# A change to a kernel

A Trainium2 kernel in raw Bass for eight cores. Each change is traced through the code before it is run; then its result is given, and at the end why.

## The inputs

From the reference program:

~~~python
D_MODEL = 1024
BATCH = 8
SEQ = 2048
DEPTH = 1
DEC_BATCH = 128
DEC_SEQ = 8
PAST_LEN = 16384
PAGE_SIZE = 128
MIX_DIM = D_MODEL
CONV_DIM = MIX_DIM // 2
CONV_HEADS = 8
CONV_W = 3
POOL_DIM = MIX_DIM - CONV_DIM
POOL_WINDOWS = (2, 4, 8, 16)
POOL_GROUPS = len(POOL_WINDOWS)
POOL_GDIM = POOL_DIM // POOL_GROUPS
POOL_HIST = max(POOL_WINDOWS) - 1
IN_DIM = 3 * CONV_DIM + POOL_DIM
D_FF = 2816
EPS = 1e-6
kernel_name = "hybrid_conv_pool_macaron_decode_step"
def setup_inputs(seed: int = 0) -> dict:
    key = jax.random.key(seed)
    ks = jax.random.split(key, 24)
    f = jnp.float32
    nrm = lambda k, shape, s: jax.random.normal(k, shape, f) * s
    return {
        "x_prompt": nrm(ks[0], (BATCH, SEQ, D_MODEL), 1.0),
        "x_sample": nrm(ks[1], (DEC_BATCH, DEC_SEQ, D_MODEL), 1.0),
        "state_conv": nrm(ks[2], (DEC_BATCH, CONV_W - 1, CONV_DIM), 0.5),
        "state_pool": nrm(ks[3], (DEC_BATCH, POOL_HIST, POOL_DIM), 1.0),
        "norm_ffn1": 1.0 + nrm(ks[4], (D_MODEL,), 0.05),
        "ffn1_gate": nrm(ks[5], (D_MODEL, D_FF), D_MODEL ** -0.5),
        "ffn1_up": nrm(ks[6], (D_MODEL, D_FF), D_MODEL ** -0.5),
        "ffn1_down": nrm(ks[7], (D_FF, D_MODEL), D_FF ** -0.5),
        "norm_mix": 1.0 + nrm(ks[8], (D_MODEL,), 0.05),
        "w_in": nrm(ks[9], (D_MODEL, IN_DIM), D_MODEL ** -0.5),
        "conv_w": nrm(ks[10], (CONV_W, CONV_DIM), CONV_W ** -0.5),
        "pool_w": nrm(ks[11], (POOL_GROUPS, POOL_GDIM, POOL_GDIM), POOL_GDIM ** -0.5),
        "pool_scale": 1.0 + nrm(ks[12], (POOL_DIM,), 0.05),
        "w_out": nrm(ks[13], (MIX_DIM, D_MODEL), MIX_DIM ** -0.5),
        "norm_ffn2": 1.0 + nrm(ks[14], (D_MODEL,), 0.05),
        "ffn2_gate": nrm(ks[15], (D_MODEL, D_FF), D_MODEL ** -0.5),
        "ffn2_up": nrm(ks[16], (D_MODEL, D_FF), D_MODEL ** -0.5),
        "ffn2_down": nrm(ks[17], (D_FF, D_MODEL), D_FF ** -0.5),
        "norm_final": 1.0 + nrm(ks[18], (D_MODEL,), 0.05),
    }
~~~

## The kernel

This version passes the check below. Parts that the changes do not touch are left out, as marked.

~~~python
import numpy as np
import concourse.bass as bass
import concourse.mybir as mybir
from concourse.bass_utils import run_bass_kernel_spmd
F32 = mybir.dt.float32
BF16 = mybir.dt.bfloat16
ALU = mybir.AluOpType
AF = mybir.ActivationFunctionType
NCORES = 8
D = 1024
DFF = 2816
KC = 8
TP = 2048
TS = 128
NT = 17
NTOK = TP + TS
SSEQ = 16
ST = 8
CONVD = 512
POOLD = 512
EPS = 1e-6
WINDOWS = (2, 4, 8, 16)
BLOCKS = {1: [[0, 1, 2, 3], [4, 5, 6, 7], [8, 9, 10, 11], [12, 13, 14, 15], [16, 17, 18], [19, 20, 21]],
          2: [[0, 1], [2, 3, 4, 5], [6, 7, 8, 9], [10, 11, 12, 13], [14, 15, 16, 17], [18, 19, 20, 21]]}
NRING = 6
NHP = 4
NFILL = 60
FILL_GAP = 250
ISSUE_GAP = 60
RATE = 285
FIRST_CUTS = [[((0, 1), (1, 2), (2, 3), (3, 4)), ((0, 2), (2, 3), (3, 4)), ((0, 2), (2, 4)), ((0, 2), (2, 4))],
              [((0, 1), (1, 2), (2, 4)), ((0, 2), (2, 4)), ((0, 2), (2, 4)), ((0, 2), (2, 4))]]
PE_TILES = 10
SAME_ENG_SYNC = True
MM = {512: 216, 256: 109, 128: 56}
class Op:
    __slots__ = ("eng", "fn", "deps", "eidx", "sig", "sem", "val", "dma", "waits", "gidx", "extra_waits",
                 "cost", "nbytes", "done", "chain", "lazy", "stop", "idle")
class Prog:
    ENGS = ("pe", "act", "dve", "pool", "sp")
    LAT = {"pe": 260, "act": 140, "dve": 150, "pool": 200, "sp": 100}
    def __init__(self):
        self.order = []
        self.byeng = {e: [] for e in self.ENGS}
        self.res = {}
    def op(self, eng, fn, reads=(), writes=(), dma=False, after=(), c=100, nbytes=0, chain=False, lazy=False, stop=False, idle=0):
        o = Op()
        o.lazy, o.stop = lazy, stop
        o.idle = FILL_GAP if lazy else idle
        o.chain = chain
        o.eng, o.fn, o.dma, o.sig = eng, fn, dma, False
        o.sem = None
        o.val = 0
        o.cost = c
        o.nbytes = nbytes
        o.extra_waits = []
        deps = set()
        for r in reads:
            st = self.res.get(r)
            if st is not None and st[0] is not None:
                deps.add(st[0])
        for w in writes:
            st = self.res.get(w)
            if st is not None:
                if st[0] is not None:
                    deps.add(st[0])
                deps.update(st[1])
        for r in reads:
            st = self.res.setdefault(r, [None, []])
            st[1].append(o)
        for w in writes:
            self.res[w] = [o, []]
        deps.update(after)
        deps.discard(o)
        o.deps = deps
        o.gidx = len(self.order)
        self.order.append(o)
        self.byeng[eng].append(o)
        return o
    def alias(self, new_ids, old_ids):
        acc = []
        for r in old_ids:
            st = self.res.get(r)
            if st is None:
                continue
            if st[0] is not None:
                acc.append(st[0])
            acc.extend(st[1])
        for n in new_ids:
            st = self.res.setdefault(n, [None, []])
            st[1].extend(acc)
    def schedule(self):
        users = {o: [] for o in self.order}
        left = {}
        for o in self.order:
            left[o] = len(o.deps)
            for d in o.deps:
                users[d].append(o)
        issued = {o: [] for o in self.order}
        last = {}
        for o in self.order:
            if o.chain:
                if o.eng in last:
                    issued[last[o.eng]].append(o)
                    left[o] += 1
                last[o.eng] = o
        ready = {e: [] for e in self.ENGS}
        at = {}
        for o in self.order:
            if not left[o]:
                at[o] = 0.0
                ready[o.eng].append(o)
        free = {e: 0.0 for e in self.ENGS}
        line = 0.0
        out = {e: [] for e in self.ENGS}
        todo = len(self.order)
        def release(o, us, w):
            for u in us:
                left[u] -= 1
                at[u] = max(at.get(u, 0.0), w + (self.LAT[u.eng] if (u.eng != o.eng or o.dma) else 30))
                if not left[u]:
                    ready[u.eng].append(u)
        while todo:
            t, _, o = min(((max(free[e], at[o]) + o.idle, o.gidx, o)
                           for e in self.ENGS for o in ready[e]), key=lambda z: z[:2])
            e = o.eng
            ready[e].remove(o)
            out[e].append(o)
            free[e] = t + o.cost
            todo -= 1
            if o.stop:
                idle = [z for z in ready["pe"] if z.lazy]
                todo -= len(idle)
                for z in idle:
                    ready["pe"].remove(z)
                    self.order.remove(z)
            release(o, issued[o], free[e] - 30)
            o.done = free[e]
            if o.dma:
                small = o.nbytes < 10000
                line = line if small else max(line, free[e] + (1500 if e == "pool" else 700)) + o.nbytes / RATE
                o.done = free[e] + 2200 if small else line + 1300
            release(o, users[o], o.done)
        self.byeng = out
        return max(o.done for o in self.order)
    def finalize(self, nc, sems, dma_sems):
        for e in self.ENGS:
            for i, o in enumerate(self.byeng[e]):
                o.eidx = i
        for o in self.order:
            best = {}
            dmadeps = []
            for d in o.deps:
                if d.dma:
                    dmadeps.append(d)
                    continue
                if (not o.dma) and d.eng == o.eng and (o.eng == "pe" or not SAME_ENG_SYNC):
                    continue
                cur = best.get(d.eng)
                if cur is None or d.eidx > cur.eidx:
                    best[d.eng] = d
            o.waits = list(best.values()) + sorted(dmadeps, key=lambda d: d.gidx)
            for d in o.waits:
                d.sig = True
        cnt = {e: 0 for e in self.ENGS}
        dcnt = {e: 0 for e in self.ENGS}
        duse = {}
        for e in self.ENGS:
            for o in self.byeng[e]:
                if o.dma:
                    pool = dma_sems[e]
                    s = pool[dcnt[e] % len(pool)]
                    dcnt[e] += 1
                    prev = duse.get(s, 0)
                    if prev:
                        o.extra_waits.append((s, prev))
                    o.sem = s
                    o.val = prev + 16
                    duse[s] = o.val
                    o.sig = True
                elif o.sig:
                    cnt[e] += 1
                    o.sem = sems[e]
                    o.val = cnt[e]
    def emit_engine(self, e, eng):
        waited = {}
        for o in self.byeng[e]:
            ws = [(d.sem, d.val) for d in o.waits] + o.extra_waits
            for (s, v) in ws:
                if waited.get(s, 0) < v:
                    eng.wait_ge(s, v)
                    waited[s] = v
            ins = o.fn(eng)
            if o.sig and ins is not None:
                ins.then_inc(o.sem, 16 if o.dma else 1)
def act_c(n):
    return 165 + int(0.85 * n)
def dve_c(n):
    return 155 + int(1.045 * n)
def build_nc():
    nc = bass.Bass("TRN2", target_bir_lowering=False)
    P = Prog()
    def din(name, shape):
        return nc.dram_tensor(name, list(shape), F32, kind="ExternalInput").ap()
    def dout(name, shape):
        return nc.dram_tensor(name, list(shape), F32, kind="ExternalOutput").ap()
# ... lines 207 to 230 left out
    xres = nc.alloc_sbuf_tensor("xres", [128, NT, D], F32)
    hT = nc.alloc_sbuf_tensor("hT", [128, KC, NTOK], BF16)
    ring = nc.alloc_sbuf_tensor("ring", [128, NRING, 4096], BF16)
    SCR = nc.alloc_sbuf_tensor("scr", [128, 4096], F32)
    hp = nc.alloc_sbuf_tensor("hp", [128, NHP, D], BF16)
    junk = nc.alloc_sbuf_tensor("junk", [128, D], BF16)
    gbc = nc.alloc_sbuf_tensor("gbc", [128, 2, D], F32)
    wsum = nc.alloc_sbuf_tensor("wsum", [128, 4, 256], F32)
    idb = nc.alloc_sbuf_tensor("idb", [128, 128], BF16)
    stt = nc.alloc_sbuf_tensor("stt", [128, 32], F32)
    ones = SCR[0:1, 3424:3552]
    grow = wsum[0:1, :, :].rearrange("p a b -> p (a b)")
    nhalf = nc.alloc_sbuf_tensor("nhalf", [128, 1], F32)
    idf = SCR[:, 3552:3680]
    deps_t = nc.alloc_sbuf_tensor("deps_t", [128, 1], F32)
    cw = nc.alloc_sbuf_tensor("cw", [128, 16], F32)
    rc = nc.alloc_sbuf_tensor("rc", [128, 16], F32)
    poolw = nc.alloc_sbuf_tensor("poolw", [128, 4, 128], F32)
    poolb = SCR[:, 3296:3552].bitcast(BF16).rearrange("p (g t) -> p g t", g=4)
    pext = nc.alloc_sbuf_tensor("pext", [128, 4, 16 + 256], F32)
    vexts = nc.alloc_sbuf_tensor("vexts", [128, 4, SSEQ * 10], F32)
    pexts = nc.alloc_sbuf_tensor("pexts", [128, 4, SSEQ * 23], F32)
# ... lines 253 to 261 left out
    vext = nc.alloc_sbuf_tensor("vext", [128, 2, 258], F32)
    vhalo = nc.alloc_sbuf_tensor("vhalo", [128, 4, 2], F32)
    Bsb2 = nc.alloc_sbuf_tensor("Bsb2", [128, 256], F32)
    tbuf2 = nc.alloc_sbuf_tensor("tbuf2", [128, 256], F32)
    FFN_SCR_IDS = [("aT", b, j, q) for b in range(2) for j in range(4) for q in range(4)] + [("sg", 0), ("sg", 1)]
    MIX_SCR_IDS = [("mixT", b, c) for b in range(2) for c in range(8)] + [("Csb",), ("Bsb",), ("tbuf",), ("Sa",), ("Sb",)]
    ps = [nc.alloc_psum_tensor("ps%d" % b, [128, 512], F32) for b in range(8)]
    def ring_gu(s):
        return ring[:, s, :].rearrange("p (j k f) -> p j k f", j=4, k=8)
    def ring_dn(s):
        return ring[:, s, :].rearrange("p (j d) -> p j d", j=4)
    P.op("pool", lambda e: e.iota(iot[:, :], [[1, 128]], base=0, channel_multiplier=-1,
                                  allow_small_or_imprecise_dtypes=True), writes=[("iot",)], c=250)
    P.op("dve", lambda e: e.tensor_single_scalar(out=idf[:, :], in_=iot[:, :], scalar=0.0, op=ALU.is_equal),
         reads=[("iot",)], writes=[("idf",)], c=230)
    ident = P.op("dve", lambda e: e.tensor_copy(out=idb[:, :], in_=idf[:, :]), reads=[("idf",)], writes=[("idb",)], c=230)
    P.op("pool", lambda e: e.memset(nhalf[:, :], -0.5), writes=[("nhalf",)], c=90)
    P.op("pool", lambda e: e.memset(deps_t[:, :], EPS), writes=[("deps_t",)], c=90)
    P.op("pool", lambda e: e.iota(rc[:, :], [[1, 16]], base=1, channel_multiplier=0,
                                  allow_small_or_imprecise_dtypes=True), writes=[("rc",)], c=150)
    P.op("dve", lambda e: e.reciprocal(out=rc[:, :], in_=rc[:, :]), reads=[("rc",)], writes=[("rc",)], c=240)
    P.op("act", lambda e: e.activation(out=stt[:, 31:32], in_=nhalf[:, :], func=AF.Silu),
         reads=[("nhalf",)], writes=[("warm",)], c=1500)
    def warm_up(e):
        ins = None
        for _ in range(4):
            ins = e.matmul(ps[5][:, 0:128], lhsT=idb[:, :], rhs=idb[:, :], start=True, stop=True)
        return ins
    ffn_w = {1: (ffn1_gate, ffn1_up, ffn1_down), 2: (ffn2_gate, ffn2_up, ffn2_down)}
    ffn_slots = {}
    mix_slots = {}
    def load_unit(W, c0, nb, slot, off=0, after=()):
        src = W[c0:c0 + nb].rearrange("j p f -> p j f")
        dst = ring[:, slot, off * 1024:(off + nb) * 1024].rearrange("p (j f) -> p j f", j=nb)
        return P.op("pool", lambda e: e.dma_start(out=dst, in_=src), dma=True,
                    writes=[("ring", slot, off + jj) for jj in range(nb)],
                    after=after, c=600 if nb == 1 else 900, nbytes=nb * 128 * 4096, chain=True,
                    idle=ISSUE_GAP if nb == 1 else 0)
    def load_ffn_part(f, b, pch, slot, off=0, after=()):
        blk = BLOCKS[f][b]
        op = load_unit(ffn_w[f]["gud".index(pch)], blk[0], len(blk), slot, off, after)
        ffn_slots[(f, b, pch)] = (slot, off)
        return op
    def load_ffn_block(f, b, slots, after=()):
        return [load_ffn_part(f, b, pch, slot, 0, after) for pch, slot in zip("gud", slots)][-1]
    def load_mix_units(names, after=()):
        for i, nm in enumerate(("C", "u", "B", "p", "o1", "o0")):
            if nm in names:
                mix_slots[nm] = i
                if nm in ("C", "u", "B", "p"):
                    load_unit(w_in, {"B": 0, "C": 1, "u": 2, "p": 3}[nm] * 4, 4, i, 0, after)
                else:
                    load_unit(w_out, int(nm[1]) * 4, 4, i, 0, after)
    first_ops = {}
    def load_first(pch, jj, after=()):
        i = "gud".index(pch)
        ffn_slots[(1, 0, pch)] = (i, 0)
        first_ops[(pch, jj)] = load_unit(ffn_w[1][i], jj, 1, i, jj, after)
    xload = {}
    def load_x(tt, after=(), eng="sp"):
        src = xp[tt * 128:(tt + 1) * 128, :] if tt < 16 else xs[:, :]
        xload[tt] = P.op(eng, lambda e: e.dma_start(out=xres[:, tt, :], in_=src),
                         writes=[("x", tt, 0), ("x", tt, 1)], dma=True, after=after, c=420 if eng == "sp" else 600, nbytes=128 * 4096, chain=True,
                         idle=0 if eng == "sp" else ISSUE_GAP)
    def load_gbc(i, g_ap):
        P.op("sp", lambda e: e.dma_start(out=gbc[:, i, :], in_=g_ap.partition_broadcast(128)),
             writes=[("gbc", i)], dma=True, c=420, nbytes=128 * 4096, chain=True)
    hp_cnt = [0]
    hp_of = {}
    g_of = [0]
    def stat(k, j):
        return stt[:, k * 4 + j:k * 4 + j + 1]
    def nA1(tt, after=()):
        k = hp_cnt[0] % NHP
        hp_cnt[0] += 1
        hp_of[tt] = k
        P.op("act", lambda e: e.activation(out=junk[:, :], in_=xres[:, tt, :], func=AF.Square,
                                           scale=float(D) ** -0.5, accum_out=stat(k, 0)),
             reads=[("x", tt, 0), ("x", tt, 1)], writes=[("st", k), ("junk",)], c=1250, after=after)
    def nA2(tt):
        k = hp_of[tt]
        P.op("pool", lambda e: e.tensor_tensor(out=stat(k, 1), in0=stat(k, 0), in1=deps_t[:, :], op=ALU.add),
             reads=[("st", k), ("deps_t",)], writes=[("st", k)], c=290)
        P.op("pool", lambda e: e.tensor_tensor(out=stat(k, 2), in0=stat(k, 1), in1=nhalf[:, :], op=ALU.pow),
             reads=[("st", k), ("nhalf",)], writes=[("st", k)], c=600)
    def nA3(tt, gi):
        k = hp_of[tt]
        P.op("dve", lambda e: e.scalar_tensor_tensor(out=hp[:, k, :], in0=xres[:, tt, :], scalar=stat(k, 2),
                                                     in1=gbc[:, gi, :], op0=ALU.mult, op1=ALU.mult),
             reads=[("x", tt, 0), ("x", tt, 1), ("st", k), ("gbc", gi)], writes=[("hp", k)], c=1290)
    last_t = [None]
    def norm_B(tt):
        k = hp_of[tt]
        def transpose_dma(e):
            return e.dma_start_transpose(out=hT[:, :, tt * 128:(tt + 1) * 128], in_=hp[:, k, :])
        last_t[0] = P.op("sp", transpose_dma, reads=[("hp", k)], writes=[("hT", tt)], dma=True, c=1240, nbytes=262144)
    tb_cnt = [0]
    def norm_B_pe(tt):
        k = hp_of[tt]
        bank = (7, 6)[tb_cnt[0] % 2]
        tb_cnt[0] += 1
        pst = ps[bank][:, :].bitcast(BF16)
        def pe_fn(e):
            ins = None
            for kc in range(KC):
                ins = e.transpose(out=pst[:, kc * 128:(kc + 1) * 128], in_=hp[:, k, kc * 128:(kc + 1) * 128],
                                  identity=idb[:, :])
            return ins
        P.op("pe", pe_fn, reads=[("hp", k), ("idb",)], writes=[("ps", bank)], c=700)
        src = pst.rearrange("p (a b) -> p a b", a=KC)
        dst = hT[:, :, tt * 128:(tt + 1) * 128]
        if tb_cnt[0] % 2 == 1 or tt >= 4:
            P.op("act", lambda e: e.activation(out=dst, in_=src, func=AF.Copy),
                 reads=[("ps", bank)], writes=[("hT", tt)], c=1030)
        else:
            P.op("dve", lambda e: e.tensor_copy(out=dst, in_=src),
                 reads=[("ps", bank)], writes=[("hT", tt)], c=1230)
    def norm(tt, gi, pe=False):
        nA1(tt)
        nA2(tt)
        nA3(tt, gi)
        (norm_B_pe if pe else norm_B)(tt)
    load_x(0)
    P.op("act", lambda e: e.dma_start(out=grow[:, :], in_=norm_ffn1.rearrange("(o d) -> o d", o=1)),
         writes=[("grow",)], dma=True, c=420, nbytes=4096)
    P.op("pool", lambda e: e.memset(ones[:, :], 1.0), writes=[("ones",)], c=90)
    load_x(1)
    load_x(2)
    for h in range(2):
        P.op("pe", lambda e, h=h: e.matmul(ps[6 + h][:, 0:512], lhsT=ones[:, :], rhs=grow[:, h * 512:(h + 1) * 512],
                                           start=True, stop=True),
             reads=[("ones",), ("grow",)], writes=[("ps", 6 + h)], c=1890)
        P.op("dve", lambda e, h=h: e.tensor_copy(out=gbc[:, 0, h * 512:(h + 1) * 512], in_=ps[6 + h][:, 0:512]),
             reads=[("ps", 6 + h)], writes=[("gbc", 0)], c=690)
    load_first("g", 0, after=(ident,))
    load_first("u", 0)
    load_x(3, eng="pool")
    for tt in range(4):
        norm(tt, 0, pe=True)
    load_first("g", 1)
    load_first("u", 1)
    load_x(4, eng="pool")
    load_first("g", 2)
    load_first("u", 2)
    load_x(5, eng="pool")
    load_first("g", 3)
    load_first("u", 3)
    load_x(6, eng="pool")
    load_x(7, eng="pool")
    load_first("d", 0, after=(xload[3],))
    load_first("d", 1, after=(xload[3],))
    load_first("d", 2, after=(xload[3],))
    load_first("d", 3, after=(xload[3],))
    load_x(8, after=(first_ops[("d",0)],))
    for tt in range(9, NT):
        load_x(tt)
    for i in range(NFILL):
        P.op("pe", warm_up, reads=[("idb",)], c=4 * (107 if i < 4 else 56), lazy=True)
    def load_late(gate):
        P.op("sp", lambda e: e.dma_start(out=cw[:, :], in_=chan[:, :]), writes=[("cw",)], dma=True, c=420, nbytes=8192, chain=True, after=(gate,))
        load_gbc(1, norm_mix)
        P.op("sp", lambda e: e.dma_start(out=pexts[:, :, :], in_=spl_d.rearrange("p (g e) -> p g e", g=4)),
             writes=[("pexts", gi) for gi in range(4)], dma=True, c=420, nbytes=750000, chain=True)
        P.op("sp", lambda e: e.dma_start(out=vexts[:, :, :], in_=sc_d.rearrange("p (g e) -> p g e", g=4)),
             writes=[("vexts", gi) for gi in range(4)], dma=True, c=420, nbytes=330000, chain=True)
        P.op("sp", lambda e: e.dma_start(out=poolw[:, :, :], in_=pool_w.rearrange("p (g d) -> p g d", g=4)),
             writes=[("poolw",)], dma=True, c=900, nbytes=262144, after=(gate,))
    def merge(a, b):
        out = []
        na, nb_ = len(a), len(b)
        ia = ib = 0
        while ia < na or ib < nb_:
            if ib >= nb_ or (ia < na and ia * nb_ <= ib * na):
                out.append(a[ia])
                ia += 1
            else:
                out.append(b[ib])
                ib += 1
        return out
    FG = [(g * 512, 512, [4 * g + i for i in range(4)]) for g in range(4)] + [(TP, TS, [16])]
    FGL = [(0, 512, [0, 1, 2, 3]), (512, 512, [4, 5, 6, 7]), (1024, 512, [8, 9, 10, 11]),
# ... lines 443 to 448 left out
    def ffn_GU_ops(f, b, grp, buf, off=0, hold=99):
# ... lines 450 to 453 left out
        for jj in range(len(blk)):
            def emit(jj=jj):
                c = gu_cnt[0]
                gu_cnt[0] += 1
                gb, ub, sk = c % 2, 2 + c % 2, c % 2
                hreads = [("hT", tt) for tt in tiles]
                def mk(slot, bank):
                    def pe_fn(e):
                        ins = None
                        for kc in range(KC):
                            ins = e.matmul(ps[bank][:, 0:N], lhsT=ring_gu(slot[0])[:, slot[1] + jj, kc, :],
                                           rhs=hT[:, kc, tok0:tok0 + N], start=(kc == 0), stop=(kc == KC - 1))
                        return ins
                    return pe_fn
                aids = [("aT", buf, jj, q) for q in range(off // 128, (off + N) // 128)]
                P.op("pe", mk(gs, gb), reads=[("ring", gs[0], gs[1] + jj)] + hreads,
                     writes=[("ps", gb)], c=8 * MM[N], after=(d_last[0],) if jj >= hold else ())
                P.op("pe", mk(us, ub), reads=[("ring", us[0], us[1] + jj)] + hreads,
                     writes=[("ps", ub)], c=8 * MM[N])
                silu[0] = P.op("act", lambda e: e.activation(out=sg[:, sk, 0:N], in_=ps[gb][:, 0:N], func=AF.Silu),
                     reads=[("ps", gb)], writes=[("sg", sk)], c=act_c(N))
                prod[0] = P.op("dve", lambda e: e.tensor_tensor(out=aT[:, buf, jj, off:off + N], in0=sg[:, sk, 0:N],
                                                      in1=ps[ub][:, 0:N], op=ALU.mult),
                     reads=[("sg", sk), ("ps", ub)], writes=aids, c=dve_c(N))
            outl.append(emit)
        return outl
    def ffn_D_ops(f, b, grp, buf):
# ... lines 481 to 484 left out
        for ti, tt in enumerate(tiles):
            for dh in range(2):
                def emit(ti=ti, tt=tt, dh=dh):
                    db = 4 + d_cnt[0] % (3 if (f, b) == (1, 0) else 4)
                    d_cnt[0] += 1
                    def pe_fn(e):
                        ins = None
                        for jj in range(nb):
                            ins = e.matmul(ps[db][:, 0:512], lhsT=aT[:, buf, jj, ti * 128:(ti + 1) * 128],
                                           rhs=ring_dn(ds)[:, do + jj, dh * 512:(dh + 1) * 512],
                                           start=(jj == 0), stop=(jj == nb - 1))
                        return ins
                    d_last[0] = P.op("pe", pe_fn, reads=[("ring", ds, do + jj) for jj in range(nb)] + [("aT", buf, jj, ti) for jj in range(nb)],
                         writes=[("ps", db)], c=nb * 216, stop=(f, b) == (1, 0))
                    xs_ = xres[:, tt, dh * 512:(dh + 1) * 512]
                    P.op("dve", lambda e: e.scalar_tensor_tensor(out=xs_, in0=ps[db][:, 0:512], scalar=0.5,
                                                                 in1=xs_, op0=ALU.mult, op1=ALU.add),
                         reads=[("ps", db), ("x", tt, dh)], writes=[("x", tt, dh)], c=690)
                outl.append(emit)
        return outl
    def interleave(a, b):
        na, nb_ = len(a), len(b)
        ia = ib = 0
        while ia < na or ib < nb_:
            if ia < na:
                a[ia]()
                ia += 1
            while ib < nb_ and (ia >= na or ib * na < ia * nb_):
                b[ib]()
                ib += 1
    def run_ffn(f, groups, last_groups, pre, post, block_start, last=None):
# ... lines 516 to 518 left out
        for idx, (b, i, g) in enumerate(items):
            for fn_ in pre.get((b, i), []):
                fn_()
            if f == 1 and b == 0 and i < 2:
                cuts = FIRST_CUTS[i]
                gu = [ffn_GU_ops(f, b, (g[0] + lo * 128, (hi - lo) * 128, g[2][lo:hi]), idx % 2, lo * 128)[jj]
                      for jj in range(len(BLOCKS[1][0])) for lo, hi in cuts[jj]]
            else:
                gu = ffn_GU_ops(f, b, g, idx % 2, hold=2 if last is not None and idx == len(items) - 1 else 99)
            dd = ffn_D_ops(f, *prev) if prev is not None else []
            if last is not None and idx == len(items) - 1:
                for u in gu[:2] + dd + gu[2:]:
                    u()
# ... lines 532 to 545 left out
    MIX_ORDER = [0, 1, 2, 3, 4, 5, 6, 8, 7]
    cv_cnt = [0]
    def psh(h):
        return ps[h][:, 0:256]
    def mix_geom(g):
        if g == 8:
            return dict(sample=True, tok0=TP, N=TS, tiles=[16], S=SSEQ, T=ST, Hp=15)
        return dict(sample=False, tok0=g * 256, N=256, tiles=[2 * g, 2 * g + 1], S=1, T=256, Hp=16)
    last_win = [None]
    def win_mm(G, nm, col, h):
        slot = mix_slots[nm]
        N, tok0 = G["N"], G["tok0"]
        def pe_fn(e):
            ins = None
            for kc in range(KC):
                ins = e.matmul(psh(h)[:, 0:N], lhsT=ring_gu(slot)[:, col, kc, :],
                               rhs=hT[:, kc, tok0:tok0 + N], start=(kc == 0), stop=(kc == KC - 1))
            return ins
        last_win[0] = P.op("pe", pe_fn, reads=[("ring", slot, col)] + [("hT", tt) for tt in G["tiles"]], writes=[("ps", h)],
             c=8 * MM[N])
    pool_ctx = {}
    def mix_pool_win(g, after=()):
        G = mix_geom(g)
        sample, N, S, T, Hp = G["sample"], G["N"], G["S"], G["T"], G["Hp"]
        def v3(ap):
            return ap.rearrange("p (s t) -> p s t", s=S)
        PB = (4, 7)
# ... lines 573 to 575 left out
            def pe_fn(e, pr=pr, bank=bank, slot=slot):
                ins = None
                for gi in (2 * pr, 2 * pr + 1):
                    for kc in range(KC):
                        ins = e.matmul(ps[bank][:, (gi % 2) * 256:(gi % 2) * 256 + N],
                                       lhsT=ring_gu(slot)[:, gi, kc, :],
                                       rhs=hT[:, kc, G["tok0"]:G["tok0"] + N], start=(kc == 0), stop=(kc == KC - 1))
                return ins
# ... lines 584 to 586 left out
        for gi in range(4):
# ... lines 588 to 598 left out
            L = Hp + T
# ... lines 600 to 626 left out
    def mix_pool_fin(g):
        G = mix_geom(g)
        mb = MIX_ORDER.index(g) % 2
        sample, N, S, T, Hp = G["sample"], G["N"], G["S"], G["T"], G["Hp"]
        def v3(ap):
            return ap.rearrange("p (s t) -> p s t", s=S)
        for gi in range(4):
# ... lines 634 to 651 left out
    def mix_conv(g, i):
        G = mix_geom(g)
        sample, N, S, T = G["sample"], G["N"], G["S"], G["T"]
        mb = MIX_ORDER.index(g) % 2
        Hc = 2
        def v3(ap):
            return ap.rearrange("p (s t) -> p s t", s=S)
# ... lines 659 to 678 left out
        win_mm(G, "B", i, hC)
        P.op("act", lambda e, hA=hA: e.activation(out=Csb[:, 0:N], in_=psh(hA)[:, 0:N], func=AF.Copy),
             reads=[("ps", hA)], writes=[("Csb",)], c=act_c(N))
        P.op("dve", lambda e, ve=ve, hB=hB: e.tensor_tensor(out=ve[:, :, Hc:Hc + T], in0=v3(Csb[:, 0:N]),
                                                            in1=v3(psh(hB)[:, 0:N]), op=ALU.mult),
             reads=[("Csb",), ("ps", hB), vid], writes=[vid], c=dve_c(N))
        P.op("act", lambda e, hC=hC, Bb=Bb: e.activation(out=Bb[:, 0:N], in_=psh(hC)[:, 0:N], func=AF.Copy),
             reads=[("ps", hC)], writes=[Bid], c=act_c(N))
        P.op("act", lambda e, ve=ve, i=i, tb=tb: e.activation(out=v3(tb[:, 0:N]), in_=ve[:, :, 2:2 + T], func=AF.Copy,
                                                              scale=cw[:, i * 3 + 2:i * 3 + 3]),
             reads=[vid, ("cw",)], writes=[tid], c=act_c(N) + 110)
        for k in (1, 0):
            P.op("dve", lambda e, ve=ve, i=i, k=k, tb=tb: e.scalar_tensor_tensor(
                out=v3(tb[:, 0:N]), in0=ve[:, :, k:k + T], scalar=cw[:, i * 3 + k:i * 3 + k + 1],
                in1=v3(tb[:, 0:N]), op0=ALU.mult, op1=ALU.add),
                reads=[vid, ("cw",), tid], writes=[tid], c=560)
        P.op("dve", lambda e, i=i, tb=tb, Bb=Bb: e.tensor_tensor(out=mixT[:, mb, i, 0:N], in0=tb[:, 0:N],
                                                                 in1=Bb[:, 0:N], op=ALU.mult),
             reads=[tid, Bid], writes=[("mixT", mb, i)], c=535)
        if not sample:
            P.op("act", lambda e, ve=ve, i=i: e.activation(out=vhalo[:, i, :], in_=ve[:, 0, T:T + 2], func=AF.Copy),
                 reads=[vid], writes=[hid], c=190)
    def fold_scale():
        for gi in range(4):
            P.op("act", lambda e, gi=gi: e.activation(out=poolb[:, gi, :], in_=poolw[:, gi, :], func=AF.Copy,
                                                      scale=cw[:, 12 + gi:13 + gi]),
                 reads=[("poolw",), ("cw",)], writes=[("poolb", gi)], c=act_c(128) + 90)
    def fold_pool(gi):
        slot = mix_slots["o1"]
        for dh in range(2):
            P.op("pe", lambda e, dh=dh: e.matmul(
                ps[5 + dh][:, 0:512], lhsT=poolb[:, gi, :], rhs=ring_dn(slot)[:, gi, dh * 512:(dh + 1) * 512],
                start=True, stop=True),
                reads=[("poolb", gi), ("ring", slot, gi)], writes=[("ps", 5 + dh)], c=216, after=(last_win[0],))
        for dh in range(2):
            P.op("act", lambda e, dh=dh: e.activation(
                out=ring_dn(slot)[:, gi, dh * 512:(dh + 1) * 512], in_=ps[5 + dh][:, 0:512], func=AF.Copy),
                reads=[("ps", 5 + dh)], writes=[("ring", slot, gi)], c=act_c(512))
    def mix_wout(g, after=()):
        G = mix_geom(g)
        mb = MIX_ORDER.index(g) % 2
        for ti, tt in enumerate(G["tiles"]):
            for dh in range(2):
                ob = (5, 6, 4, 7)[2 * ti + dh]
                def pe_fn(e, ti=ti, dh=dh, ob=ob):
                    ins = None
                    for c in range(8):
                        slot = mix_slots["o%d" % (c // 4)]
                        ins = e.matmul(ps[ob][:, 0:512], lhsT=mixT[:, mb, c, ti * 128:(ti + 1) * 128],
                                       rhs=ring_dn(slot)[:, c % 4, dh * 512:(dh + 1) * 512],
                                       start=(c == 0), stop=(c == 7))
                    return ins
                P.op("pe", pe_fn, reads=[("ring", mix_slots["o%d" % h], j) for h in range(2) for j in range(4)] +
                     [("mixT", mb, c) for c in range(8)], writes=[("ps", ob)], c=8 * 216, after=after)
                xs_ = xres[:, tt, dh * 512:(dh + 1) * 512]
                P.op("dve", lambda e, xs_=xs_, ob=ob: e.tensor_tensor(out=xs_, in0=ps[ob][:, 0:512], in1=xs_,
                                                                      op=ALU.add),
                     reads=[("ps", ob), ("x", tt, dh)], writes=[("x", tt, dh)], c=690)
    out_dmas = []
    def state_out(dst, src, ids):
        out_dmas.append(P.op("sp", lambda e: e.dma_start(out=dst, in_=src), reads=ids, dma=True, c=420, nbytes=100000))
    def finish_tile(tt):
        nA1(tt, (silu[0],) if tt == 15 else ())
        if tt in (13, 14, 15):
# ... lines 743 to 747 left out
            for q in range(2):
                P.op("dve" if tt == 15 else "pool", lambda e, q=q: e.tensor_tensor(
                    out=buf[:, q * 512:(q + 1) * 512], in0=xres[:, tt, q * 512:(q + 1) * 512],
                    in1=gbc[:, 1, q * 512:(q + 1) * 512], op=ALU.mult),
                    reads=[("x", tt, q), ("gbc", 1)], writes=[("xs", i, q)], c=690 if tt == 15 else 1280,
                    after=(prod[0],) if tt == 15 and q else ())
        nA2(tt)
        if tt != 15:
            finish_out(tt)
    def finish_out(tt, after=()):
        k = hp_of[tt]
        if tt in (13, 14, 15):
            i = tt % 2
            buf = gbc[:, 0, :] if i == 0 else wsum[:, :, :].rearrange("p a b -> p (a b)")
            if tt == 15:
                P.op("dve", lambda e: e.tensor_scalar(out=xres[:, tt, :], in0=buf, scalar1=stat(k, 2), scalar2=None, op0=ALU.mult),
                     reads=[("st", k), ("xs", i, 0), ("xs", i, 1)], writes=[("x", tt, 0), ("x", tt, 1)], c=620, after=after)
            else:
                P.op("act", lambda e: e.activation(out=xres[:, tt, :], in_=buf, func=AF.Copy, scale=stat(k, 2)),
                     reads=[("st", k), ("xs", i, 0), ("xs", i, 1)], writes=[("x", tt, 0), ("x", tt, 1)], c=1050, after=after)
        else:
            P.op("dve", lambda e: e.scalar_tensor_tensor(out=xres[:, tt, :], in0=xres[:, tt, :], scalar=stat(k, 2),
                                                         in1=gbc[:, 1, :], op0=ALU.mult, op1=ALU.mult),
                 reads=[("st", k), ("gbc", 1)], writes=[("x", tt, 0), ("x", tt, 1)], c=1290, after=after)
        dst = yp[tt * 128:(tt + 1) * 128, :] if tt < 16 else ys[:, :]
        out_dmas.append(P.op("sp", lambda e: e.dma_start(out=dst, in_=xres[:, tt, :]),
                             reads=[("x", tt, 0), ("x", tt, 1)], dma=True, c=420, nbytes=128 * 4096))
    def finish_last(f, b, grp, buf):
        nb = len(BLOCKS[f][b])
        tt = grp[2][0]
# ... lines 778 to 783 left out
        def part(e, c0, n, bank, jjs):
            ins = None
            for jj in jjs:
                ins = e.matmul(ps[bank][:, 0:n], lhsT=aT[:, buf, jj, 0:128], rhs=ring_dn(ds)[:, do + jj, c0:c0 + n],
                               start=(jj == 0), stop=(jj == nb - 1))
            return ins
        def down(c0, n, bank, jjs, after):
            return P.op("pe", lambda e: part(e, c0, n, bank, jjs), reads=[("ring", ds, do + jj) for jj in jjs] +
                        [("aT", buf, jj, 0) for jj in jjs], writes=[("ps", bank)], after=after, c=len(jjs) * MM[n])
        early = [down(c0, n, bank, range(0, nb - 2), ()) for c0, n, bank in pieces]
        before = tuple(early)
        for i, (c0, n, bank) in enumerate(pieces):
            before = (down(c0, n, bank, range(nb - 2, nb), before),)
            xs_ = xres[:, tt, c0:c0 + n]
            evicts.append(P.op("dve", lambda e, xs_=xs_, n=n, bank=bank: e.scalar_tensor_tensor(
                out=xs_, in0=ps[bank][:, 0:n], scalar=0.5, in1=xs_, op0=ALU.mult, op1=ALU.add),
                reads=[("ps", bank), ("xl", i)], writes=[("xl", i)], c=dve_c(n)))
            if i != 1:
                j, c1 = i // 2, 512 * (i // 2)
                square = P.op("act", lambda e, j=j, c1=c1: e.activation(out=junk[:, 0:512], in_=xres[:, tt, c1:c1 + 512], func=AF.Square,
                                                               scale=float(D) ** -0.5, accum_out=st[:, j:j + 1]),
                     reads=[("xl", i), ("xl", (0, 0, 1)[i])], writes=[("sl", j), ("junk",)], c=act_c(512) + 190)
        finish_out(15, (evicts[-1],))
        P.op("dve", lambda e: e.tensor_tensor(out=gbc[:, 0, 512:1024], in0=xres[:, tt, 512:1024],
                                              in1=gbc[:, 1, 512:1024], op=ALU.mult),
             reads=[("xl", 1), ("xl", 2), ("gbc", 1)], writes=[("xg", 1)], c=535)
        P.op("dve", lambda e: e.scalar_tensor_tensor(out=st[:, 4:5], in0=st[:, 0:1], scalar=EPS, in1=st[:, 1:2],
                                                     op0=ALU.add, op1=ALU.add),
             reads=[("sl", 0), ("sl", 1)], writes=[("sl", 4)], c=100)
        P.op("pool", lambda e: e.tensor_tensor(out=st[:, 6:7], in0=st[:, 4:5], in1=nhalf[:, :], op=ALU.pow),
             reads=[("sl", 4), ("nhalf",)], writes=[("sl", 6)], c=600)
        P.op("dve", lambda e: e.scalar_tensor_tensor(out=xres[:, tt, 0:512], in0=xres[:, tt, 0:512], scalar=st[:, 6:7],
                                                     in1=gbc[:, 1, 0:512], op0=ALU.mult, op1=ALU.mult),
             reads=[("sl", 6), ("gbc", 1), ("xl", 0)], writes=[("xl", 0)], c=680)
        P.op("act", lambda e: e.activation(out=xres[:, tt, 512:1024], in_=gbc[:, 0, 512:1024], func=AF.Copy,
                                           scale=st[:, 6:7]),
             reads=[("sl", 6), ("xg", 1)], writes=[("xl", 1), ("xl", 2)], c=act_c(512))
        out_dmas.append(P.op("sp", lambda e: e.dma_start(out=ys[:, 0:512], in_=xres[:, tt, 0:512]),
                             reads=[("xl", 0)], dma=True, c=420, nbytes=128 * 2048))
        out_dmas.append(P.op("act", lambda e: e.dma_start(out=ys[:, 512:1024], in_=xres[:, tt, 512:1024]),
                             reads=[("xl", 1), ("xl", 2)], dma=True, c=420, nbytes=128 * 2048))
    P.alias([("F", gi) for gi in range(4)], [("grow",)])
    P.alias([("poolb", gi) for gi in range(4)], [("iot",), ("ones",)])
    pre1 = {}
    for g in range(1, len(FG)):
        pre1[(0, g - 1)] = [lambda tt=tt: norm(tt, 0, pe=tt < PE_TILES) for tt in FG[g][2]]
    def slots1(b):
        return (3, 4, 5) if b % 2 else (0, 1, 2)
    def block_start1(b):
        if b == 0:
            load_late(load_ffn_block(1, 1, slots1(1), after=(last_t[0],)))
        elif b < 5:
            load_ffn_block(1, b + 1, slots1(b + 1))
        else:
            load_mix_units(["C", "u", "B"])
    pre1[(0, len(FG) - 1)] = [lambda: block_start1(0)]
    late = [12, 13, 14, 15, 16]
    run_ffn(1, FG, FG, pre1, lambda g: [norm(tt, 1) for tt in g[2] if tt not in late], lambda b: block_start1(b) if b else None)
    load_gbc(0, norm_ffn2)
    load_mix_units(["p", "o1", "o0"])
    P.alias(MIX_SCR_IDS, FFN_SCR_IDS)
    def slots2(b):
        return (1, 2, 4) if b % 2 else (3, 0, 5)
    for gi_, g in enumerate(MIX_ORDER):
        before = MIX_ORDER[gi_ - 1] if gi_ else None
        final = gi_ == len(MIX_ORDER) - 1
        if gi_ == 0:
            fold_scale()
            for i in range(4):
                mix_conv(g, i)
            mix_pool_win(g, (last_win[0],))
            mix_pool_fin(g)
            continue
        if final:
            mix_pool_win(g)
            load_ffn_part(2, 0, "g", 3, 0)
            load_ffn_part(2, 0, "u", 3, 2)
        if gi_ == 1:
            fold_pool(0)
        mix_conv(g, 0)
        if gi_ == 1:
            fold_pool(1)
        if not final:
            mix_pool_win(g)
        mix_conv(g, 1)
        if gi_ == 1:
            fold_pool(2)
            mix_conv(g, 2)
            fold_pool(3)
            mix_pool_fin(g)
            mix_conv(g, 3)
        mix_wout(before, (last_win[0],) if gi_ == 1 else ())
        for tt in mix_geom(before)["tiles"]:
            norm(tt, 0)
        if gi_ != 1:
            mix_pool_fin(g)
            mix_conv(g, 2)
            mix_conv(g, 3)
        if gi_ in (1, 2, 3):
            for tt in late[:2]:
                norm(tt, 1)
            del late[:2]
        if g == 8:
            state_out(ncs.rearrange("p (g e) -> p g e", g=4), vexts[:, :, :], [("vexts", i) for i in range(4)])
            state_out(nps.rearrange("p (g e) -> p g e", g=4), pexts[:, :, :], [("pexts", i) for i in range(4)])
    load_ffn_part(2, 0, "d", 0)
    mix_wout(7)
    for tt in mix_geom(7)["tiles"]:
        norm(tt, 0)
    state_out(ncp[:, :], vhalo[:, :, :].rearrange("p g e -> p (g e)"), [("vhalo", i) for i in range(4)])
    state_out(npp.rearrange("p (g e) -> p g e", g=4), pext[:, :, 0:16], [("pext", gi) for gi in range(4)])
    load_gbc(1, norm_final)
    P.alias(FFN_SCR_IDS, MIX_SCR_IDS)
    def block_start2(b):
        if b == 0:
            load_ffn_block(2, 1, slots2(1), after=(last_t[0],))
        elif b < 5:
            load_ffn_block(2, b + 1, slots2(b + 1))
    run_ffn(2, FG, FGL, {}, lambda g: [finish_tile(tt) for tt in g[2]], block_start2, last=finish_last)
    P.schedule()
    fin = P.op("sp", lambda e: None)
    fin.deps = set(out_dmas)
    from contextlib import ExitStack
    with ExitStack() as es:
        sems = {e: es.enter_context(nc.semaphore("sem_" + e)) for e in Prog.ENGS}
        dma_sems = {
            "pool": [es.enter_context(nc.semaphore("dq_pool%d" % i)) for i in range(24)],
            "sp": [es.enter_context(nc.semaphore("dq_sp%d" % i)) for i in range(32)],
            "act": [es.enter_context(nc.semaphore("dq_act%d" % i)) for i in range(2)], "pe": [], "dve": [],
        }
        P.finalize(nc, sems, dma_sems)
        block = es.enter_context(nc.Block())
        @block.sync
        def _(e):
            P.emit_engine("sp", e)
        @block.gpsimd
        def _(e):
            P.emit_engine("pool", e)
        @block.scalar
        def _(e):
            P.emit_engine("act", e)
        @block.vector
        def _(e):
            P.emit_engine("dve", e)
        @block.tensor
        def _(e):
            P.emit_engine("pe", e)
    return nc
_NC_CACHE = {}
def kernel(x_prompt, x_sample, state_conv, state_pool,
           norm_ffn1, ffn1_gate, ffn1_up, ffn1_down,
           norm_mix, w_in, conv_w, pool_w, pool_scale, w_out,
           norm_ffn2, ffn2_gate, ffn2_up, ffn2_down, norm_final):
    f32 = lambda a: np.ascontiguousarray(np.asarray(a, dtype=np.float32))
    x_prompt, x_sample, state_conv, state_pool = map(f32, (x_prompt, x_sample, state_conv, state_pool))
    def by_column(w):
        w = f32(w)
        return np.ascontiguousarray(w.reshape(KC, 128, w.shape[1] // 128, 128).transpose(2, 1, 0, 3)).reshape(-1, 128, D)
    def by_row(w):
        return f32(w).reshape(-1, 128, D)
    chan = np.concatenate([f32(conv_w).reshape(3, 4, 128).transpose(2, 1, 0).reshape(128, 12),
                           f32(pool_scale).reshape(4, 128).T], axis=1)
    shared = dict(norm_ffn1=f32(norm_ffn1), ffn1_gate=by_column(ffn1_gate), ffn1_up=by_column(ffn1_up),
                  ffn1_down=by_row(ffn1_down),
                  norm_mix=f32(norm_mix), w_in=by_column(w_in), chan=f32(chan),
                  pool_w=f32(f32(pool_w).transpose(2, 0, 1).reshape(128, 512)), w_out=by_row(w_out),
                  norm_ffn2=f32(norm_ffn2), ffn2_gate=by_column(ffn2_gate), ffn2_up=by_column(ffn2_up),
                  ffn2_down=by_row(ffn2_down), norm_final=f32(norm_final))
    def by_channel(s, width):
        s = s.reshape(SSEQ, -1, 4, 128).transpose(3, 2, 0, 1)
        s = np.pad(s, ((0, 0), (0, 0), (0, 0), (0, width - s.shape[3])))
        return np.ascontiguousarray(s).reshape(128, 4 * SSEQ * width)
    in_maps = []
    for c in range(NCORES):
# ... lines 958 to 961 left out
        m["spl"] = by_channel(state_pool[c * SSEQ:(c + 1) * SSEQ], 23)
        in_maps.append(m)
    if "nc" not in _NC_CACHE:
        _NC_CACHE["nc"] = build_nc()
# ... lines 966 to 980 left out
~~~

## The check

Each version is built for the chip and then run in the instruction-level simulator with its race detector on. The run must end, and the outputs must be finite and agree with the reference within bounds. A version can fail by a data race, a semaphore race, a deadlock, NaN or inf, wrong values, a read of memory that it has not written, or a refusal by the build. The simulator fills memory that was never written with NaN and refuses most reads of bytes that still belong to an earlier tile.

## Change 1, to the kernel above

~~~diff
--- before.py
+++ after.py
@@ -30,7 +30,7 @@
 RATE = 285
 FIRST_CUTS = [[((0, 1), (1, 2), (2, 3), (3, 4)), ((0, 2), (2, 3), (3, 4)), ((0, 2), (2, 4)), ((0, 2), (2, 4))],
               [((0, 1), (1, 2), (2, 4)), ((0, 2), (2, 4)), ((0, 2), (2, 4)), ((0, 2), (2, 4))]]
-PE_TILES = 10
+PE_TILES = 8
 SAME_ENG_SYNC = True
 MM = {512: 216, 256: 109, 128: 56}
 class Op:
@@ -350,11 +350,11 @@
                                                      in1=gbc[:, gi, :], op0=ALU.mult, op1=ALU.mult),
              reads=[("x", tt, 0), ("x", tt, 1), ("st", k), ("gbc", gi)], writes=[("hp", k)], c=1290)
     last_t = [None]
-    def norm_B(tt):
+    def norm_B(tt, f1):
         k = hp_of[tt]
         def transpose_dma(e):
             return e.dma_start_transpose(out=hT[:, :, tt * 128:(tt + 1) * 128], in_=hp[:, k, :])
-        last_t[0] = P.op("sp", transpose_dma, reads=[("hp", k)], writes=[("hT", tt)], dma=True, c=1240, nbytes=262144)
+        last_t[0] = P.op("act" if f1 and tt < 12 else "sp", transpose_dma, reads=[("hp", k)], writes=[("hT", tt)], dma=True, c=1240, nbytes=262144)
     tb_cnt = [0]
     def norm_B_pe(tt):
         k = hp_of[tt]
@@ -376,11 +376,11 @@
         else:
             P.op("dve", lambda e: e.tensor_copy(out=dst, in_=src),
                  reads=[("ps", bank)], writes=[("hT", tt)], c=1230)
-    def norm(tt, gi, pe=False):
+    def norm(tt, gi, pe=False, f1=False):
         nA1(tt)
         nA2(tt)
         nA3(tt, gi)
-        (norm_B_pe if pe else norm_B)(tt)
+        norm_B_pe(tt) if pe else norm_B(tt, f1)
     load_x(0)
     P.op("act", lambda e: e.dma_start(out=grow[:, :], in_=norm_ffn1.rearrange("(o d) -> o d", o=1)),
          writes=[("grow",)], dma=True, c=420, nbytes=4096)
@@ -826,7 +826,7 @@
     P.alias([("poolb", gi) for gi in range(4)], [("iot",), ("ones",)])
     pre1 = {}
     for g in range(1, len(FG)):
-        pre1[(0, g - 1)] = [lambda tt=tt: norm(tt, 0, pe=tt < PE_TILES) for tt in FG[g][2]]
+        pre1[(0, g - 1)] = [lambda tt=tt: norm(tt, 0, pe=tt < PE_TILES, f1=True) for tt in FG[g][2]]
     def slots1(b):
         return (3, 4, 5) if b % 2 else (0, 1, 2)
     def block_start1(b):
@@ -909,7 +909,7 @@
         dma_sems = {
             "pool": [es.enter_context(nc.semaphore("dq_pool%d" % i)) for i in range(24)],
             "sp": [es.enter_context(nc.semaphore("dq_sp%d" % i)) for i in range(32)],
-            "act": [es.enter_context(nc.semaphore("dq_act%d" % i)) for i in range(2)], "pe": [], "dve": [],
+            "act": [es.enter_context(nc.semaphore("dq_act%d" % i)) for i in range(6)], "pe": [], "dve": [],
         }
         P.finalize(nc, sems, dma_sems)
         block = es.enter_context(nc.Block())
~~~

### Trace

1. The diff, hunk by hunk.
- `PE_TILES` 10 → 8: tiles 8 and 9 of the first norm leave `norm_B_pe` (banks 7 and 6) for the DMA transpose.
- `norm_B(tt, f1)`: the transpose `hp[:, k, :]` → `hT[:, :, tt*128:(tt+1)*128]` is issued from "act" when `f1 and tt < 12`, else from "sp".
- `norm` gains `f1=False` and passes it on.
- `pre1` calls `norm` with `f1=True` for tiles 4 to 16.
- `dma_sems["act"]` grows from 2 to 6.

2. Which tile takes which path? `pre1[(0, g-1)]` holds `FG[g][2]`: g=1 tiles 4–7, g=2 tiles 8–11, g=3 tiles 12–15, g=4 tile 16.
- Tiles 4–7: `tt < 8`, TensorE.
- Tiles 8–11: DMA transposes from act.
- Tiles 12–16: DMA transposes from sp.
- All other callers leave `f1` False, or set `pe=True` (tiles 0–3).
Before the change every `dma_start_transpose` came from sp; now two queues transpose.

3. Is the operand legal on act? The Trainium skill, "DMA: Bandwidth & Descriptors", gives the DMA transpose to the SP and ACT queues, with a 2-byte dtype and an SBUF destination. `hp` and `hT` are BF16 SBUF tensors with 128 partitions. The destination offset for tile 8 is 8·128·2 = 2048 bytes, and the row step is 2176·2 = 4352 bytes; both divide by 32. The instruction is legal taken singly.

4. Semaphores on act. DMAs on act: the `grow` load, four transposes, and the last `ys[:, 512:1024]` store, six in all. `s = pool[dcnt[e] % len(pool)]` with six semaphores gives each its own, `prev` = 0, `val` = 16. Each reader waits for the full 16. On sp the count falls by two (tiles 10, 11), and reuse stays guarded by `o.extra_waits.append((s, prev))`. Total semaphores: 5 + 24 + 32 + 6 = 67. No wait can be met by a foreign increment.

5. Read of `hp` and its reuse. `k = hp_cnt % 4`; tiles 0–16 are normed in order, so tile tt takes slot tt % 4: tile 8 slot 0, tile 11 slot 3, tile 12 slot 0, tile 16 slot 0. The transpose has `reads=[("hp", k)]`, so it depends on `nA3(tt)` on dve. In `finalize` the skip needs `not o.dma`, and the engines differ anyway, so act waits on `sem_dve`. `nA3(tt+4)` has `writes=[("hp", k)]`, and `deps.update(st[1])` makes it wait for the transpose's semaphore through `dmadeps`. Both directions are ordered.

6. Readers of `hT`. The gate and up matmuls carry `hreads = [("hT", tt) for tt in tiles]`; group 2 waits on the four act semaphores at 16. The later `norm(tt, 1)` transposes write `("hT", tt)` and so wait for the earlier writer and readers of that tile. Each transpose writes only its own 128 columns.

7. What goes with the removed TensorE transposes of tiles 8 and 9? `tb_cnt` ends at 8 instead of 10; bank 7 for tile 8 and bank 6 for tile 9 are no longer written, and two act copies vanish. Banks 6 and 7 remain tracked by `("ps", bank)`, so their next writers depend on the previous readers. `last_t[0]` at `block_start1(0)` is still tile 16's transpose, since `pre1[(0, 4)]` runs after `pre1[(0, 3)]`. No tracked dependency is lost.

8. Can the new act neighbours deadlock? The act queue holds the Squares of `nA1`, the Silus and now four transposes. The printed `schedule` places an op only when `left[u]` reaches 0, so all queues follow one global order in which dependencies come first. A blocking wait on act points only backward in that order; `extra_waits` point to earlier DMAs of the same queue. No cycle forms. Placing the transpose between `nA1` ops only delays act.

9. Can act transposes and sp transposes be in flight together? The Trainium skill, "DMA: Bandwidth & Descriptors", states that transposes issued from SP and from ACT are separate streams that can silently corrupt both destinations when in flight together, and that the later stream's first transpose must wait for the earlier stream's full completion count. Call the transpose of tile n T(n).
- T(12), sp, depends on `nA3(12)`, and on nothing through `("hT", 12)`, which has no earlier access. `nA3(12)` writes slot 0 and waits for T(8) at 16. So T(12) follows T(8).
- T(13) follows T(9) through slot 1, T(14) follows T(10), T(15) follows T(11) through slot 3.
- T(12) against T(9), T(10), T(11): `nA3(12)` depends on `x` tile 12, `("st", 0)`, `("gbc", 0)` and T(8). `nA1(12)` on act writes `("junk",)`, which orders it after `nA1(11)`, a compute op. Even if T(9)–T(11) stand before `nA1(12)` in the act queue, that is issue only; the same page states that completion is not FIFO per issuing engine.
- The transposes carry neither `chain=True` nor `after=`.
No printed line makes T(12) wait for `dq_act` of T(9), T(10) or T(11).

10. Could an indirect path close it? One such path would be a dve op placed before `nA3(12)` that waits, directly or through TensorE, for those semaphores. `nA3(13..15)` do, but `nA1(12)` precedes `nA1(13)` through `junk`, and tile 12 is free earlier, so the scheduler has reason to place `nA3(12)` first. The group 2 product ops depend on T(8)–T(11) through the matmuls, but `pre1[(0, 2)]` is emitted before group 2's gate and up ops, and `nA3(12)` has the lower `gidx` and is ready once T(8) completes, sooner than a product that needs T(11). Tile 12's load on sp could delay it in the cost model, which would close the gap only by accident of placement. Parts of `run_ffn` are left out; the printed dependencies give no such edge. T(12) with T(11), and probably T(13) and T(14) with T(11), are unordered.

11. What kind of failure is this? The byte ranges are disjoint: T(11) writes `hT` columns 1408–1535 from slot 3, T(12) writes 1536–1663 from slot 0. The conflict is over the shared crossbar, between two DMAs that no semaphore orders. On the chip the result is wrong finite values. How the simulator or the build reports overlapping transpose streams, the Trainium skill does not say. An ordering check by the race detector is the closest fit, because the defect is a missing wait, present whatever the timing.

12. Weighing. Legality, semaphore counts, `hp` reuse, `hT` readers, banks and queue order all close on printed lines. One defect stands: sp's first transpose, T(12), waits for T(8) only and not for T(9)–T(11) on act. The forecast is a failure reported as a race between the two transposing streams. A build refusal or wrong values are second, and a pass remains possible if the simulator tracks only byte overlap, since the destinations are disjoint.

Verdict before the run: it fails with a data race (chance of passing: 35 in 100).

### Result

The version failed with a data race.

~~~text
RaceCondition: Serialization hazard (transpose DMA then transpose DMA): the earlier instruction completes at semaphore $163 >= 16 and engine SP has only waited for $163 >= 0 when the current instruction issues; two descriptor streams (different issuing engines or SWDGE queues) may have crossbar transposes in flight at the same time. On trn2 both complete with status ok while whole source rows can land in the wrong columns of both destinations. Make that engine wait for the value the earlier instruction completes at, its full completion count: a smaller count, or waiting only until the earlier instruction has issued, is not enough.
Earlier instruction:
I-1044 : ACT DmaTransposeAnt out=[dt.bfloat16@hT_set+1152:[[17408, 128], [2176, 8], [1, 128]]] in=[dt.bfloat16@hp_set+1024:[[4096, 128], [1, 1024]]] tile_src_rows=16 tile_src_cols=128  update:S[dq_act2]+=16
Current instruction:
I-60 :  SP DmaTransposeAnt out=[dt.bfloat16@hT_set+1536:[[17408, 128], [2176, 8], [1, 128]]] in=[dt.bfloat16@hp_set:[[4096, 128], [1, 1024]]] tile_src_rows=16 tile_src_cols=128  update:S[dq_sp12]+=16
~~~

## Trying a fix

Step 9 found this fault. The ACT side, I-1044 at `hT_set+1152` (9·128, `dq_act2`), is T(9); the SP side, I-60 at `hT_set+1536` (12·128, `dq_sp12`), is T(12). Every sp transpose has to depend on all four act transposes.

~~~diff
--- before.py
+++ after.py
@@ -351,9 +351,14 @@
              reads=[("x", tt, 0), ("x", tt, 1), ("st", k), ("gbc", gi)], writes=[("hp", k)], c=1290)
     last_t = [None]
+    act_t = []
     def norm_B(tt, f1):
+        on_act = f1 and tt < 12
         k = hp_of[tt]
         def transpose_dma(e):
             return e.dma_start_transpose(out=hT[:, :, tt * 128:(tt + 1) * 128], in_=hp[:, k, :])
-        last_t[0] = P.op("act" if f1 and tt < 12 else "sp", transpose_dma, reads=[("hp", k)], writes=[("hT", tt)], dma=True, c=1240, nbytes=262144)
+        last_t[0] = P.op("act" if on_act else "sp", transpose_dma, reads=[("hp", k)], writes=[("hT", tt)], dma=True, c=1240, nbytes=262144,
+                         after=() if on_act else tuple(act_t))
+        if on_act:
+            act_t.append(last_t[0])
     tb_cnt = [0]
     def norm_B_pe(tt):
~~~

Tiles 8 to 11 are recorded before tile 12, so `act_t` is full when the first sp transpose is created. Whichever sp transpose is placed first then waits for 16 on each of four unshared act semaphores. The added edges point backward in record order, so they close no cycle, and they add no semaphore. The main risk is that `schedule` reorders other work and exposes a missing dependency elsewhere; the tracked resources make that unlikely. Chance of passing: 92 in 100.

The patched version passed the check.

The pass confirms that SP's transposes no longer issue before the act transposes complete; the patched version was not run on a chip. The patch cures the fault: tiles 8–11 stay on act, and whichever sp transpose `schedule` places first waits for all four at 16. It gives up the overlap of the two transposing streams, which the rule forbids, and SP work placed behind those waits is held too. No other printed place issues a DMA transpose.

## Why change 1 failed

The rule comes from the Trainium skill, "DMA: Bandwidth & Descriptors": the later stream's first transpose must wait for the earlier stream's full completion count. Before the change every `dma_start_transpose` came from sp, so there was a single stream and nothing to order.

On a chip the results could be wrong: that page reports that two such streams in flight together can silently corrupt both destinations on trn2. A chip run of either version: not run.

The trace in hindsight. Step 9 decided it and holds: T(12) follows T(8) through slot 0, and no printed dependency makes it wait for T(9)–T(11); the message shows the missing wait for T(9). Step 10 singled out T(11), while the pair reported is T(9) then T(12).

Step 10 guessed at placement and at `run_ffn`, which is partly left out; the run shows that no indirect path covered T(9). Step 4's count of six act DMAs covered printed lines only, and `dq_act2` fits the order `grow`, T(8), T(9). Step 11's doubt is settled: the race detector reports unordered transpose streams although the bytes are disjoint. Step 11 also called wrong finite values the result on the chip, which is too certain: the page says that the streams can corrupt the destinations, not that they always do.

To carry over. When a change moves some DMA transposes to a second issuing queue, list for each transpose of the later queue the completion semaphores it has waited for, and check that every earlier transpose of the other queue is covered at its full count. Buffer-slot reuse orders the transpose that shares the slot; by itself it does not order the transposes issued after that one: here T(12) follows T(8), but not T(9).
